# A change to a kernel

A Trainium2 kernel in raw Bass. Each change is traced through the code before it is run; then its result is given, and at the end why.

## The inputs

From the reference program:

~~~python
D_MODEL = 1024
BATCH = 1
SEQ = 512
DEPTH = 1
HEAD_DIM = 64
ATTN_HEADS = 8
ATTN_W = ATTN_HEADS * HEAD_DIM
CONV_W = 256
MEM_HEADS = 4
MEM_W = MEM_HEADS * HEAD_DIM
MIX_W = ATTN_W + CONV_W + MEM_W
N_MEM = 256
DILATED_PATTERNS = ((128, 1), (512, 4), (2048, 16))
ROPE_THETA = 500000.0
ROT_DIM = HEAD_DIM // 4
CONV_K = 31
FFN_CONV_K = 3
D_FF = 2816
IN_COLS = 3 * ATTN_W + 2 * CONV_W + MEM_W
SPLITS = (ATTN_W, 2 * ATTN_W, 3 * ATTN_W, 3 * ATTN_W + 2 * CONV_W)
NORM_EPS = 1e-6
NEG_INF = -1e30
DEPTH_2 = 2
FOX_HEADS = 8
NSA_HEADS = 8
NSA_KV_HEADS = 2
NSA_GROUP = NSA_HEADS // NSA_KV_HEADS
CMP_BLOCK = 32
CMP_STRIDE = 16
CMP_HIDDEN = 4 * HEAD_DIM
SEL_BLOCK = 64
SEL_TOPK = 16
WINDOW = 512
Q_BLOCK = 128
ROPE_DIM = HEAD_DIM // 4
D_FF_2 = 4 * D_MODEL
RMS_EPS = 1e-6
FORGET_BIAS_INIT = 3.0
FORCE_SCORE = 1e6
NEG_BIG = -1e30
FOX_W = FOX_HEADS * HEAD_DIM
NSA_W = NSA_HEADS * HEAD_DIM
KV_W = NSA_KV_HEADS * HEAD_DIM
D_IN = sum(SPLITS_2)
def setup_inputs(seed=0):
    out = dict(first_inputs(seed))
    for name, value in second_inputs(seed + 1).items():
        if name != "x":
            out[name + "_2"] = value
    return out
def setup_inputs(seed=0):
    import zlib
    import numpy as np
    out = dict(_drawn_inputs(seed))
    spreads = {}
    factors = {'mix_norm_g': 6.98,
     'mem_norm_g': 8.0,
     'q_norm_g': 8.0,
     'k_norm_g': 8.0,
     'mq_norm_g': 8.0,
     'mk_norm_g': 8.0,
     'conv_dw_b': 4.167,
     'conv_ln_g': 6.126,
     'conv_ln_b': 7.287,
     'ffn_norm_g': 3.717,
     'ffn_dw_b': 3.722,
     'norm_mix_2': 7.44,
     'b_forget_2': 5.378,
     'cmp_pos_2': 8.0,
     'cmp_b1_2': 8.0,
     'cmp_b2_2': 8.0,
     'norm_mlp_2': 3.831,
     'norm_final_2': 2.867}
    for name, (base, spread) in spreads.items():
        noise = np.random.default_rng([zlib.crc32(name.encode()), seed]).standard_normal(out[name].shape)
        drawn = base * np.exp(spread * noise) if base else spread * noise
        out[name] = __import__('jax').numpy.asarray(drawn.astype(out[name].dtype))
    for name, factor in factors.items():
        out[name] = (out[name] * factor).astype(out[name].dtype)
    return out
~~~

## The kernel

This version passes the check below. Parts that the changes do not touch are left out, as marked.

~~~python
import numpy as np
import concourse.bass as bass
from concourse import mybir
from contextlib import ExitStack
P = 128
S = 512
D = 1024
DC = D // P
HD = 64
NMEM = 256
CONV_K, CONV_W = 31, 256
HALO = CONV_K // 2
# ... lines 13 to 19 left out
RING = 3
B_IN1, B_OUT1, B_UP1, B_DOWN1 = 0, 22, 30, 74
DOWN1_BLOCKS = 3
B_L = B_DOWN1 + DC * DOWN1_BLOCKS
# ... lines 24 to 30 stand in the diff
_PAR = [("mix_g", 8), ("mem_g", 8), ("q_g", 1), ("k_g", 1), ("mq_g", 1), ("mk_g", 1), ("inv_freq", 1),
        ("eps", 1), ("eps64", 1), ("ffn_g", 8), ("conv_w", 2 * CONV_K), ("conv_b", 2), ("ln_g", 2), ("ln_b", 2), ("ffn_w", 44 * 3),
        ("ffn_b", 44), ("norm_final", 8)]
for _l in range(LAYERS):
# ... lines 35 to 41 left out
NPAR = _at
EARLY = PAR["ffn_g"][0]
def build(nc, xT, memT, positions, wstream, params, fconst, bconst, lncount, trig2, out):
# ... lines 45 to 48 left out
    with ctx:
        KIB = 1024
        base = 16512
        def at(name, shape, dtype, offset):
            return nc.alloc_sbuf_tensor_at(name, [P, *shape], dtype, offset=base + offset)
        def sem(name):
            return ctx.enter_context(nc.semaphore(name))
        w_raw = at("w_raw", [RING, 1024], f32, 0)
# ... lines 57 to 59 left out
        hn_hi = at("hn_hi", [DC, S], f32r, 52 * KIB)
        hn_lo = at("hn_lo", [DC, S], f32r, 68 * KIB)
        R = 84 * KIB
        T = R + 88 * KIB
# ... lines 64 to 67 left out
        km = at("km", [2, 2, NMEM], f32, R + 36 * KIB)
        vm = at("vm", [2, 256], f32, R + 40 * KIB)
        conv_in = at("conv_in", [2, S + 2 * HALO], f32, R + 42 * KIB)
        lnr = at("lnr", [S], f32, T + 12 * KIB)
# ... lines 72 to 77 stand in the diff
        srow = at("srow", [2, S], f32, R + 75 * KIB)
        vt1 = at("vt1", [2, S], f32, R + 75 * KIB)
        cos1 = at("cos1", [S], f32, R + 79 * KIB)
        sin1 = at("sin1", [S], f32, R + 81 * KIB)
        mem_x = at("mem_x", [DC, NMEM], f32, R)
        mn_hi = at("mn_hi", [DC, NMEM], f32r, R + 51 * KIB)
        mn_lo = at("mn_lo", [DC, NMEM], f32r, R + 59 * KIB)
        angle = at("angle", [3, S], f32, R + 8 * KIB)
        pos_i = at("pos_i", [S], dt.int32, R + 14 * KIB)
# ... lines 87 to 121 left out
        sq = at("sq", [2, S], f32, T)
        rt = at("rt", [S], f32, T + 4 * KIB)
        ri = at("ri", [S], f32, T + 6 * KIB)
        tmp = at("tmp", [3, S], f32, T + 8 * KIB)
        t1 = at("t1", [S], f32, T + 14 * KIB)
        acc = t1
# ... lines 128 to 135 left out
        Q = T + 16 * KIB
        par = at("par", [NPAR], f32, Q)
        Q += (NPAR * 4 + 31) // 32 * 32
        fc = at("fc", [5 * P + S + 32], f32, Q)
# ... lines 140 to 142 left out
        neg_g = at("neg_g", [2], f32, Q)
# ... lines 144 to 155 left out
        def pcol(name, i=0, n=1):
            a = PAR[name][0] + i
            return par[:, a:a + n]
        ps = [ctx.enter_context(nc.psum_tensor(f"bank{i}", [P, S], f32)) for i in range(8)]
        w_loaded = [sem(f"w_loaded{i}") for i in range(RING)]
        zero_set, w_rounded, w_split, blocks_done = sem("zero_set"), sem("w_rounded"), sem("w_split"), sem("blocks_done")
        x_loaded = [sem(f"x_loaded{n}") for n in range(4)]
        mem_loaded, par_loaded, mask_loaded, pos_loaded, lnc_loaded = (
# ... lines 164 to 170 stand in the diff
        act_took, dve_took, dve_chain, act_chain = (
            sem(n) for n in ("act_took", "dve_took", "dve_chain", "act_chain"))
        qk_sq, qk_sum, qk_var, qk_rt, qk_ri, qk_wide, qk_row, qk_raw, qk_final, rope_sum = (
            sem(n) for n in ("qk_sq", "qk_sum", "qk_var", "qk_rt", "qk_ri", "qk_wide", "qk_row", "qk_raw", "qk_final",
                             "rope_sum"))
        rotated, roped, v_turned, v_kept = sem("rotated"), sem("roped"), sem("v_turned"), sem("v_kept")
        trig_angle, trig_ready = sem("trig_angle"), sem("trig_ready")
        scored, row_min, row_exp, p_turned, p_kept, pv_done, o_kept = (
            sem(n) for n in ("scored", "row_min", "row_exp", "p_turned", "p_kept", "pv_done", "o_kept"))
        conv_taps, ln_sum, ln_centred, ln_sq, ln_rt, ln_full, ln_hi, ln_lo = (
            sem(n) for n in ("conv_taps", "ln_sum", "ln_centred", "ln_sq", "ln_rt", "ln_full", "ln_hi", "ln_lo"))
        o_turned, o_hi, o_lo = sem("o_turned"), sem("o_hi"), sem("o_lo")
        ff_lin, ff_silu, ff_full, ff_sq, ff_hi, ff_lo = (
            sem(n) for n in ("ff_lin", "ff_silu", "ff_full", "ff_sq", "ff_hi", "ff_lo"))
        mix_full, mix_rounded, mix_split = sem("mix_full"), sem("mix_rounded"), sem("mix_split")
        fg_turned, fg_abs, fg_exp, fg_log, fg_cum, fg_parts = (
            sem(n) for n in ("fg_turned", "fg_abs", "fg_exp", "fg_log", "fg_cum", "fg_parts"))
        cmp_full, cmp_out, cmp_biased, cmp_rot, cmp_kept = (
            sem(n) for n in ("cmp_full", "cmp_out", "cmp_biased", "cmp_rot", "cmp_kept"))
        c_scored, c_shift, c_exp, c_prob, c_turned, c_kept, c_pv, c_o = (
            sem(n) for n in ("c_scored", "c_shift", "c_exp", "c_prob", "c_turned", "c_kept", "c_pv", "c_o"))
        trig2_loaded, out_full, out_stored = sem("trig2_loaded"), sem("out_full"), sem("out_stored")
# ... lines 193 to 197 left out
        def tile(kind, i, block, n, bank=None):
# ... lines 199 to 202 left out
        IN1 = []
        for n, (kind, i) in enumerate(IN1_ORDER):
            IN1.append(tile(kind, i, B_IN1 + n, 1, n if n < 4 else (n - 4) % 3))
        QK = {t: e for e, t in enumerate(t for t in IN1 if tiles[t][0] in ("q", "k", "qm", "km"))}
        ROPE = {t: n for n, t in enumerate(t for t in IN1 if tiles[t][0] in ("q", "k"))}
# ... lines 208 to 210 left out
        OUT1 = [tile("add", m, B_OUT1 + m, 1) for m in range(DC)]
        UP1 = [tile(("fg", "fu")[i % 2], i // 2, B_UP1 + i, 1) for i in range(44)]
        DN1 = [tile("add", m, B_DOWN1 + DOWN1_BLOCKS * m, DOWN1_BLOCKS) for m in range(DC)]
# ... lines 214 to 218 left out
        for l in range(LAYERS):
# ... lines 220 to 230 left out
            for half in range(2):
                u = o + UPDOWN + 32 * half
                ph[f"up{half}"] = [tile("relu", i, u + i, 1) for i in range(16)]
                ph[f"down{half}"] = [tile("add", m, u + 16 + 2 * m, 2) for m in range(DC)]
            LIN.append(ph)
        def idx_of_rope(t):
            return tiles[t][1] + (4 if tiles[t][0] == "kr" else 0)
        def filled(t):
            return tiles[t][2] + tiles[t][3]
# ... lines 240 to 246 stand in the diff
            SCALED[t] = len(SCALED) + 1
        NORM_G = {0: "mix_g", 1: "mem_g", 2: "ffn_g", 3: "norm_mix0", 4: "norm_mlp0", 5: "norm_mix1",
                  6: "norm_mlp1", 7: "norm_final"}
        U1 = [("b1", h, t) for h in range(8) for t in range(TT)] + [("mem", h, t) for h in range(4) for t in range(TT)]
        UF = [("fox", h, t) for h in range(8) for t in range(TT)]
        UN = [(k, h, t) for k in ("sel", "win") for h in range(8) for t in range(TT)]
        units, FIRST = list(U1), {"b1": 0}
# ... lines 254 to 259 left out
        def width(u):
            kind, _, t = units[u][:3]
            return S if kind == "b1" else NMEM if kind == "mem" else P * (t + 1)
        def turn_bank(u1, c):
            return (u1 + c) % 3 if c < 3 else c
        LN_AT, TURN_AT = 33, (38, 40, 42, 44)
        LIN_OF = {FIRST["fox", l]: l for l in range(LAYERS)}
        RUNS = [(RING, B_L + TURNS), (B_L + TURNS + 24, B_L + LAYER_BLOCKS + TURNS),
                (B_L + LAYER_BLOCKS + TURNS + 24, NBLOCKS)]
# ... lines 269 to 279 stand in the diff
                    sp.wait_ge(blocks_done, b + (1 - RING))
                else:
                    sp.wait_ge(w_split, b + (1 - RING))
                sp.dma_start(w_raw[:, slot, :], wstream[b]).then_inc(w_loaded[slot], 16)
            for b0, b1 in RUNS:
                with sp.Fori(0, (b1 - b0) // RING) as turn:
                    for j in range(RING):
                        load((b0 + j) % RING, turn * RING + (b0 + j))
# ... lines 288 to 294 left out
        def _(pool):
            def split(slot, loads, b, first=False):
                pool.wait_ge(w_loaded[slot], loads * 16)
                if not first:
                    pool.wait_ge(blocks_done, b + (1 - RING))
                nc.gpsimd.tensor_tensor(w_hi[:, slot, :], w_raw[:, slot, :], zeros,
                                        ALU.add).then_inc(w_rounded, 1)
                pool.wait_ge(w_rounded, b + 1)
                nc.gpsimd.tensor_tensor(w_lo[:, slot, :], w_raw[:, slot, :], w_hi[:, slot, :].bitcast(f32),
                                        ALU.subtract).then_inc(w_split, 1)
# ... lines 305 to 309 left out
            for b0, b1 in RUNS:
# ... lines 311 to 315 left out
                if b1 < NBLOCKS:
                    with pool.Fori(0, 4) as turn:
                        for j in range(6):
                            slot, loads = (b1 + j) % RING, turn * 2 + ((b1 + j) // RING + 1)
                            if j in (0, 2):
                                pool.wait_ge(w_loaded[slot], loads * 16)
# ... lines 322 to 327 left out
        def _(pe):
            last_on_bank = {}
            def linear(t, hi, lo, cols_, chunks, ready=None, first_chunk=0, last=True, base=0, part=None):
                kind, i, block_, n, bank, _, _ = tiles[t]
                c0, c1 = part or (0, chunks)
                if c0 == 0:
                    if bank in last_on_bank:
                        pe.wait_ge(*took(last_on_bank[bank]))
                    last_on_bank[bank] = t
                for c in range(c0, c1):
                    b_, j = block_ + (c + base) // 8, (c + base) % 8
                    if j == 0 or c == 0:
                        pe.wait_ge(w_split, b_ + 1)
                    if ready is not None:
                        pe.wait_ge(ready[0], ready[1] + c + 1)
                    wh, wl = w_hi[:, b_ % RING, j * P:(j + 1) * P], w_lo[:, b_ % RING, j * P:(j + 1) * P]
                    a_h, a_l = hi[:, first_chunk + c, 0:cols_], lo[:, first_chunk + c, 0:cols_]
                    nc.tensor.matmul(ps[bank][:, 0:cols_], wh, a_h, start=c == 0, stop=False)
                    nc.tensor.matmul(ps[bank][:, 0:cols_], wh, a_l, start=False, stop=False)
                    mm = nc.tensor.matmul(ps[bank][:, 0:cols_], wl, a_h, start=False, stop=c == chunks - 1)
                    if last and (j == 7 or c == chunks - 1):
                        mm.then_inc(blocks_done, 1)
            def linear_w1(t, half):
                kind, n, block_, _, bank, _, _ = tiles[t]
                if half == 0:
                    pe.wait_ge(*took(last_on_bank[bank]))
# ... lines 354 to 362 left out
            def norm_mean(n, cols_=S):
                last = (DC - 1) % 2
                for part in range(2):
                    if part == 0:
                        pe.wait_ge(norm_acc, (DC - 2) * (n + 1))
                        if n == 1:
                            pe.wait_ge(rs_kept, 1)
                        elif n == 2:
                            pe.wait_ge(qk_final, len(QK))
                        elif n > 2:
# ... lines 373 to 379 stand in the diff
                mm.then_inc(norm_sum, 1)
            def norm_spread(n, cols_=S):
                pe.wait_ge(norm_ri, max(n, 1))
                for t in range(cols_ // P):
                    col = ri[:, t:t + 1]
# ... lines 385 to 403 left out
            def rotate(n, src, cols_=S):
                if 0 < n <= len(ROPE):
                    pe.wait_ge(rope_sum, n)
                elif n:
                    pe.wait_ge(roped, n - len(ROPE))
                nc.tensor.matmul(ps[5][:, 0:cols_], rot, src, start=True, stop=True).then_inc(rotated, 1)
# ... lines 410 to 413 left out
            def attend(u0, u1, gates_from=None, gate_tiles=()):
                for i in range(u0, u1 + 4):
                    if i < u1:
                        kind, h, t = units[i][:3]
                        bank, w = ps[i % 3], width(i)
                        if kind == "b1":
                            q_, k_ = q1[:, h // 2, t * P:(t + 1) * P], k1[:, h // 2, h % 2, :]
                        elif kind == "mem":
                            q_, k_ = qm[:, h // 2, t * P:(t + 1) * P], km[:, h // 2, h % 2, :]
                        elif kind == "fox":
                            q_, k_ = qa[:, h // 2, t * P:(t + 1) * P], ka[:, h // 2, h % 2, 0:w]
                        else:
# ... lines 426 to 431 stand in the diff
                        if kind == "fox":
                            nc.tensor.matmul(bank[:, 0:w], headsel[0:96, h, :], c3[0:96, 0:w], start=False, stop=False)
                        if not plain:
                            mm = nc.tensor.matmul(bank[:, t * P:w], identb, causal, start=False, stop=True)
# ... lines 436 to 499 left out
            def compressed(u0, n):
                t, step = n // 8, n % 8
                done = TT * LIN_OF[u0] + t
                if step == 1:
                    if t == 0:
                        pe.wait_ge(cmp_kept, 2 * (LIN_OF[u0] + 1))
                        pe.wait_ge(*took(last_on_bank[3]))
# ... lines 507 to 533 left out
            for i in range(len(IN1) + 2):
                if i < len(IN1):
                    t = IN1[i]
                    if tiles[t][0] in ("km", "vm"):
                        linear(t, mn_hi, mn_lo, NMEM, DC, (norm_lo, DC) if tiles[t][:2] == ("km", 0) else None)
# ... lines 539 to 552 stand in the diff
                    w = tokens(t)
                    if t in QK:
                        pe.wait_ge(qk_sq, QK[t] + 1)
                        if QK[t]:
                            pe.wait_ge(qk_var, QK[t])
                        for c in range(w // P):
                            mm = nc.tensor.matmul(ps[4][:, 2 * c:2 * c + 2], sq[:, QK[t] % 2, c * P:(c + 1) * P],
                                                  headmean[:, 0:P:HD], start=True, stop=True)
                        mm.then_inc(qk_sum, 1)
                    if t in ROPE:
                        pe.wait_ge(qk_raw, QK[t] + 1)
                        rotate(ROPE[t], tmp[:, ROPE[t] % 2, :])
                    if t in TURNED:
                        pe.wait_ge(*took(t))
                        if TURNED[t]:
                            pe.wait_ge(v_kept, TURNED[t])
                        turn_tile(vt1[:, TURNED[t] % 2, :], 6, w // P).then_inc(v_turned, 1)
                if 0 <= i - 2 < len(IN1) and IN1[i - 2] in QK:
                    t = IN1[i - 2]
                    e = QK[t]
# ... lines 573 to 583 stand in the diff
            turn_outputs(4, [o1[:, :, c * P:(c + 1) * P] for c in (4, 5)])
            pe.wait_ge(o_lo, 4)
            linear(OUT1[0], mix_hi, mix_lo, S, DC, part=(0, 4))
            pe.wait_ge(ln_lo, 2)
            pe.wait_ge(o_lo, 6)
            linear(OUT1[0], mix_hi, mix_lo, S, DC, part=(4, DC))
            for t in OUT1[1:]:
                linear(t, mix_hi, mix_lo, S, DC)
# ... lines 592 to 597 left out
            for l in range(LAYERS):
                ph = LIN[l]
                jobs = ph["in"]
                for i in range(len(jobs) + 2):
# ... lines 602 to 613 left out
                    if 0 <= i - 1 < len(jobs):
# ... lines 615 to 620 left out
                        if kind == "v":
                            pe.wait_ge(*took(t))
                            pe.wait_ge(v_kept, v_done)
                            turn_tile(sq[:, v_done % 2, :], 6, TT).then_inc(v_turned, 1)
# ... lines 625 to 642 left out
                    if i == 18:
                        pe.wait_ge(cmp_biased, l + 1)
                        pe.wait_ge(roped, roped_n - len(ROPE))
                        nc.tensor.matmul(ps[5][:, 0:2 * NCMP], rot, t1[:, 0:2 * NCMP], start=True,
                                         stop=True).then_inc(cmp_rot, 1)
                    if i == 25:
                        pe.wait_ge(*took(ph["cmp"][3]))
# ... lines 650 to 673 left out
                for half in range(2):
                    up = ph[f"up{half}"]
                    if half == 0:
                        linear_pair(up[0], up[1], (norm_lo, DC * (4 + 2 * l)), 4 + 2 * l)
                    for t in up[2 * (1 - half):]:
                        linear(t, hn_hi, hn_lo, S, DC)
                    for n, t in enumerate(ph[f"down{half}"]):
                        linear(t, hid_hi, hid_lo, S, 16, (ff_lo, 22 + 32 * l + 16 * half) if n == 0 else None)
            norm(7)
        @block.scalar
# ... lines 684 to 708 stand in the diff
                for c in range(DC):
                    act.wait_ge(dve_took, tiles[NORM_AFTER[n][c]][6])
                    if c >= 2:
                        act.wait_ge(norm_acc, (DC - 2) * n + max(c - 2, 1))
                    else:
                        act.wait_ge(norm_sum, n)
                    A(sq[:, c % 2, :], src[:, c, :], ACT.Square).then_inc(norm_sq, 1)
                act.wait_ge(norm_sum, n + 1)
                A(rt[:, 0:TT], ps[7][:, 0:TT], ACT.Sqrt, bias=pcol("eps")).then_inc(norm_rt, 1)
            def norm_ahead(n, ts_):
                for c in range(DC):
                    act.wait_ge(dve_took, tiles[ts_[c]][6])
                    A(hn_hi[:, c, :], x[:, c, :], ACT.Identity, scale=pcol(NORM_G[n], c)).then_inc(norm_hi, 1)
                    if c >= 2:
                        act.wait_ge(norm_acc, (DC - 2) * n + max(c - 2, 1))
                    else:
                        act.wait_ge(norm_sum, n)
                    A(sq[:, c % 2, :], x[:, c, :], ACT.Square).then_inc(norm_sq, 1)
                act.wait_ge(norm_sum, n + 1)
                A(rt[:, 0:TT], ps[7][:, 0:TT], ACT.Sqrt, bias=pcol("eps")).then_inc(norm_rt, 1)
                act.wait_ge(norm_row, n)
                A(rs[:, :], ps[7][:, :], ACT.Copy).then_inc(rs_kept, 1)
            def attend(u0, u1, gates_from=None, gate_tiles=()):
                for i in range(u0, u1 + 2):
# ... lines 733 to 737 left out
                    if g is not None and g >= 0 and (i - gates_from) % 4 == 0:
                        act.wait_ge(*took(gate_tiles[g]))
# ... lines 740 to 751 left out
            def between1(i):
                if i == LN_AT + 2:
                    for c in range(2):
                        act.wait_ge(ln_centred, c + 1)
                        A(sqc[:, c, :], conv_acc[:, c, :], ACT.Square).then_inc(ln_sq, 1)
                if i == LN_AT + 4:
                    act.wait_ge(ln_sum, 2)
                    A(lnr[:, :], ps[3][:, :], ACT.Sqrt, bias=pcol("eps")).then_inc(ln_rt, 1)
# ... lines 760 to 775 left out
                        act.wait_ge(c_pv, done)
                    A(cprobT[:, :], ps[3][:, 0:256], ACT.Copy).then_inc(c_kept, 1)
            def keep_turned(n0, dests, banks):
                for n, d in enumerate(dests):
# ... lines 780 to 793 stand in the diff
                if i < len(IN1):
                    t = IN1[i]
                    kind, idx, _, _, bank = tiles[t][:5]
                    w = tokens(t)
                    if kind == "gg":
                        act.wait_ge(rs_applied, SCALED[t])
                        if idx:
                            act.wait_ge(*took(IN1[0]))
                        A(tmp[:, 2, :], ps[bank][:, :], ACT.Sigmoid).then_inc(act_took, 1)
                    elif t in QK:
                        e = QK[t]
# ... lines 805 to 812 stand in the diff
                                act.wait_ge(rotated, ROPE[t] - 1)
                            A(tmp[:, ROPE[t] % 2, :], ps[bank][:, :], ACT.Identity,
                              scale=neg_g[:, 0:1] if kind == "q" else pcol("k_g")).then_inc(qk_raw, 1)
                        elif kind == "qm":
                            A(qm[:, idx, :], ps[bank][:, :], ACT.Identity, scale=neg_g[:, 1:2]).then_inc(qk_raw, 1)
                        else:
                            g_ = PAR["mk_g"][0]
                            A(km[0:64, idx, 0, :], ps[bank][0:64, 0:w], ACT.Identity, scale=par[0:64, g_:g_ + 1])
                            A(km[64:128, idx, 1, :], ps[bank][64:128, 0:w], ACT.Identity,
                              scale=par[64:128, g_:g_ + 1]).then_inc(qk_raw, 1)
# ... lines 823 to 825 left out
                    elif t in TURNED:
# ... lines 827 to 829 left out
                        A(vt1[:, TURNED[t] % 2, 0:w], ps[bank][:, 0:w], ACT.Copy).then_inc(act_took, 1)
                if 1 <= i:
# ... lines 832 to 834 left out
                    if t in QK:
# ... lines 836 to 843 left out
                        else:
                            act.wait_ge(*took(IN1[2]))
# ... lines 846 to 848 left out
                    if t in TURNED:
                        act.wait_ge(v_turned, TURNED[t] + 1)
                        if TURNED[t] == 0:
                            act.wait_ge(norm_cols, 1)
# ... lines 853 to 885 left out
            for l in range(LAYERS):
# ... lines 887 to 890 left out
                for i in range(len(jobs) + 1):
                    if i < len(jobs):
                        t = jobs[i]
                        kind, idx, _, _, bank = tiles[t][:5]
# ... lines 895 to 945 left out
                for half in range(2):
                    for i, t in enumerate(ph[f"up{half}"]):
                        n = 22 + 32 * l + 16 * half + i
                        act.wait_ge(*took(t))
# ... lines 950 to 952 left out
                        A(sq[:, n % 2, :], tmp[:, n % 3, :], ACT.Square).then_inc(ff_sq, 1)
                        act.wait_ge(ff_sq, n - 21)
                        A(hid_hi[:, i, :], sq[:, n % 2, :], ACT.Copy).then_inc(ff_hi, 1)
# ... lines 956 to 961 left out
        def _(dve):
            V = nc.vector
            chain = [0]
            def link(ins):
                chain[0] += 1
                ins.then_inc(dve_chain, 1)
                dve.wait_ge(dve_chain, chain[0])
            def norm_add(n, c, cols_=S):
# ... lines 970 to 977 stand in the diff
            def scale(t):
                dve.wait_ge(blocks_done, filled(t))
                bank = ps[tiles[t][4]]
                V.tensor_tensor(bank[:, :], bank[:, :], rs[:, :], ALU.mult).then_inc(rs_applied, 1)
            def norm(n, src):
                norm_inverse(n)
# ... lines 984 to 987 left out
            def norm_low(n, src, hi, lo):
                for c in range(DC):
                    dve.wait_ge(norm_hi, DC * n + c + 1)
                    V.scalar_tensor_tensor(out=lo[:, c, :], in0=src[:, c, :], scalar=pcol(NORM_G[n], c),
                                           in1=hi[:, c, :].bitcast(f32), op0=ALU.mult, op1=ALU.subtract).then_inc(norm_lo, 1)
            def norm_columns(n, cols_=S):
                a, b = (0, TT) if n == 0 else (TT, TT + cols_ // P)
                dve.wait_ge(norm_rt, n + 1)
                V.tensor_scalar(cols[:, 3, a:b], ps[7][:, 0:b - a], EPS, EPS, ALU.add, ALU.mult)
                V.reciprocal(cols[:, 2, a:b], rt[:, 0:b - a]).then_inc(norm_cols, 1)
            taps = [0]
            def conv_tap():
                n = taps[0]
                if n == 2 * CONV_K:
                    return
                taps[0] += 1
                c, k = n // CONV_K, n % CONV_K
                src, w = conv_in[:, c, k:k + S], pcol("conv_w", c * CONV_K + k)
# ... lines 1006 to 1012 stand in the diff
                    ins = V.scalar_tensor_tensor(out=conv_acc[:, 0, :] if c == 0 and k == CONV_K - 1 else run, in0=src,
                                                 scalar=w, in1=run, op0=ALU.mult, op1=ALU.add)
                ins.then_inc(conv_taps, 1)
            def between1(i):
                if i < LN_AT:
                    conv_tap()
                if i == LN_AT + 1:
                    dve.wait_ge(ln_sum, 1)
                    for c in range(2):
                        V.tensor_tensor(conv_acc[:, c, :], conv_acc[:, c, :], ps[3][:, :], ALU.subtract).then_inc(ln_centred, 1)
# ... lines 1023 to 1028 left out
                if i - 1 in TURN_AT:
                    c = TURN_AT.index(i - 1)
                    dve.wait_ge(o_hi, c + 1)
                    V.tensor_tensor(mix_lo[:, c, :], ps[3][:, :], mix_hi[:, c, :].bitcast(f32),
                                    ALU.subtract).then_inc(o_lo, 1)
            def compressed(u0, n):
                t, step = n // 8, n % 8
                done = TT * LIN_OF[u0] + t
                if step == 1:
# ... lines 1038 to 1042 left out
                    V.tensor_tensor(crow[:, 0:8 * NCMP].rearrange("p (h n) -> p h n", h=8), sc, mnb,
                                    ALU.subtract).then_inc(c_shift, 1)
# ... lines 1045 to 1104 left out
            def keep_turned(n0, pairs, banks):
                for n, (hi, lo) in enumerate(pairs):
                    dve.wait_ge(o_hi, n0 + n + 1)
                    V.tensor_tensor(lo, ps[banks[n]][:, :], hi.bitcast(f32), ALU.subtract).then_inc(o_lo, 1)
            def add_residual(ts_, n=None):
                for m, t in enumerate(ts_):
                    dve.wait_ge(blocks_done, filled(t))
                    V.tensor_tensor(x[:, m, :], ps[tiles[t][4]][:, :], x[:, m, :], ALU.add).then_inc(dve_took, 1)
                    if n is not None and 2 <= m < DC - 1:
                        norm_add(n, m - 1)
                    if n is not None and n < 7:
                        dve.wait_ge(norm_hi, DC * n + m + 1)
                        V.scalar_tensor_tensor(out=hn_lo[:, m, :], in0=x[:, m, :], scalar=pcol(NORM_G[n], m),
                                               in1=hn_hi[:, m, :].bitcast(f32), op0=ALU.mult,
                                               op1=ALU.subtract).then_inc(norm_lo, 1)
# ... lines 1120 to 1125 stand in the diff
            TWO_PI = 2 * np.pi
            C1 = 6.28125
            C2 = float(np.float32(np.round((TWO_PI - C1) * 2 ** 21) / 2 ** 21))
            C3 = TWO_PI - C1 - C2
            MAGIC = 12582912.0
            PI = 3.1415925
            ang, turns, red = (angle[:, i, :] for i in range(3))
            link(V.tensor_copy(pos_f[:, :], pos_i[:, :]))
            link(V.tensor_scalar(ang, pos_f[:, :], pcol("inv_freq"), None, ALU.mult))
            link(V.tensor_scalar(turns, ang, 1.0 / TWO_PI, MAGIC, ALU.mult, ALU.add))
# ... lines 1136 to 1153 stand in the diff
            V.memset(km[0:64, :, 1, :], 0.0)
            dve.wait_ge(rs_kept, 1)
            for i in range(len(IN1) + 2):
                if i == 3:
                    dve.wait_ge(mem_loaded, 16)
                    norm_low(1, mem_x, mn_hi, mn_lo)
                    for c in range(1, DC - 1):
                        norm_add(1, c, NMEM)
                if i == 4:
# ... lines 1163 to 1169 stand in the diff
                    scale(IN1[i - 1])
                    scale(IN1[i])
                    dve.wait_ge(*took(IN1[i]))
                    dve.wait_ge(rs_applied, SCALED[IN1[i]])
                    V.tensor_tensor(conv_in[:, c, HALO:HALO + S], ps[tiles[IN1[i - 1]][4]][:, :], tmp[:, 2, :],
                                    ALU.mult).then_inc(dve_took, 1)
# ... lines 1176 to 1181 stand in the diff
                    dve.wait_ge(qk_sum, e + 1)
                    if e >= 2:
                        dve.wait_ge(qk_wide, e - 1)
                    V.tensor_tensor(cols[:, 0, half].rearrange("p (t h) -> p t h", h=2),
                                    ps[4][:, 0:n8].rearrange("p (t h) -> p t h", h=2),
                                    bass.AP(extra.tensor, extra.offset, [extra.ap[0], [1, n8 // 2], [0, 2]]),
                                    ALU.add).then_inc(qk_var, 1)
# ... lines 1189 to 1192 left out
                                                scalar=64.0 if kind in ("q", "qm") else 1.0, in1=cols[:, 1, half],
                                                op0=ALU.mult, op1=ALU.mult))
                    link(V.scalar_tensor_tensor(out=cols[:, 0, tall], in0=cols[:, 0, tall], scalar=-0.5,
# ... lines 1196 to 1213 stand in the diff
                    e, w = QK[t], tokens(t)
                    dve.wait_ge(qk_row, e + 1)
                    if t in ROPE:
                        n = ROPE[t]
                        part = (t1, ri)[n % 2]
                        dve.wait_ge(rope_sum, n + 1)
                        if kind == "q":
                            V.tensor_tensor(q1[:, idx, :], ps[7][:, :], part[:, :], ALU.mult).then_inc(qk_final, 1)
                        else:
                            V.tensor_tensor(k1[0:64, idx, 0, :], ps[7][0:64, :], part[0:64, :], ALU.mult)
                            V.tensor_tensor(k1[64:128, idx, 1, :], ps[7][64:128, :], part[64:128, :],
                                            ALU.mult).then_inc(qk_final, 1)
                    elif kind == "qm":
                        dve.wait_ge(qk_raw, e + 1)
                        V.tensor_tensor(qm[:, idx, :], ps[7][:, :], qm[:, idx, :], ALU.mult).then_inc(qk_final, 1)
                    else:
                        dve.wait_ge(qk_raw, e + 1)
# ... lines 1231 to 1236 stand in the diff
                dve.wait_ge(ln_hi, c + 1)
                V.tensor_tensor(mix_lo[:, 4 + c, :], lny[:, c, :], mix_hi[:, 4 + c, :].bitcast(f32),
                                ALU.subtract).then_inc(ln_lo, 1)
            keep_turned(4, [(mix_hi[:, c, :], mix_lo[:, c, :]) for c in (6, 7)], (4, 5))
            add_residual(OUT1, 2)
            norm_inverse(2)
            dve.wait_ge(rs_kept, 2)
            for j in range(22 + 1):
                for k in range(2):
# ... lines 1246 to 1248 left out
                    if p_ >= 0 and k == 0:
                        dve.wait_ge(*took(UP1[2 * p_ + 1]))
# ... lines 1251 to 1253 left out
                    if p_ >= 0 and k == 1:
                        dve.wait_ge(ff_full, p_ + 1)
                        dve.wait_ge(ff_hi, p_ + 1)
                        V.tensor_tensor(hid1_lo[:, p_, :], tmp[:, p_ % 3, :], hid1_hi[:, p_, :].bitcast(f32),
                                        ALU.subtract).then_inc(ff_lo, 1)
                    if j < 22:
# ... lines 1260 to 1264 left out
                        V.scalar_tensor_tensor(out=y[:, 0:S - 1], in0=src[:, 1:S], scalar=pcol("ffn_w", 3 * ch + 2),
                                               in1=y[:, 0:S - 1], op0=ALU.mult, op1=ALU.add).then_inc(dve_took, 1)
            add_residual(DN1, 3)
            roped_n, turned = len(ROPE), 6
            for l in range(LAYERS):
# ... lines 1270 to 1284 left out
                for i in range(len(jobs) + 2):
# ... lines 1286 to 1347 left out
                    if 0 <= i - 2 < len(jobs) and tiles[jobs[i - 2]][0] in ("qr", "kr"):
                        t = jobs[i - 2]
                        kind, idx, _, _, bank = tiles[t][:5]
# ... lines 1351 to 1432 left out
    at = {"ga": (glu, 0, 256), "gg": (glu, 128, 256), "q": (w, 0, P), "k": (w, 512, P), "v": (w, 1024, P),
          "qm": (w, 2048, P), "km": (kvm, 0, P), "vm": (kvm, 256, P)}
    out = []
    for kind, n in IN1_ORDER:
# ... lines 1437 to 1463 left out
def _params(i):
    f = np.float32
    par = np.zeros((P, NPAR), f)
    def put(name, a):
        at, w = PAR[name]
# ... lines 1469 to 1506 left out
def _constants():
# ... lines 1508 to 1519 left out
    fconst = np.concatenate([np.eye(P, dtype=f), rot, headmean, np.full((P, P), 1 / D, f),
# ... lines 1521 to 1527 left out
        for part in (0, 32, 64):
# ... lines 1529 to 1541 left out
def kernel(**inputs):
# ... lines 1543 to 1545 left out
    fconst, bconst, lnc, trig2 = _constants()
# ... lines 1547 to 1559 left out
~~~

## The check

Each version is built for the chip and then run in the instruction-level simulator with its race detector on. The run must end, and the outputs must be finite and agree with the reference within bounds. A version can fail by a data race, a semaphore race, a deadlock, NaN or inf, wrong values, a read of memory that it has not written, or a refusal by the build. The simulator fills memory that was never written with NaN and refuses most reads of bytes that still belong to an earlier tile.

## Change 1, to the kernel above

~~~diff
--- before.py
+++ after.py
@@ -24,7 +24,7 @@
 IN1_ORDER = [("ga", 0), ("gg", 0), ("ga", 1), ("gg", 1), ("v", 0), ("q", 0), ("k", 0), ("v", 1), ("q", 1), ("k", 1),
              ("km", 0), ("q", 2), ("k", 2), ("km", 1), ("q", 3), ("k", 3), ("vm", 0), ("qm", 0), ("v", 2), ("qm", 1),
              ("vm", 1), ("v", 3)]
-IN1_TAPS = [0] * 4 + [2] * 18 + [0]
+IN1_TAPS = {5: 4, 8: 3, 11: 3, 14: 3, 17: 5, 18: 3, 19: 5, 20: 3, 21: 4}
 IN2, TURNS, GATES, BOTH, OUT2, UPDOWN = 0, 7, 31, 47, 55, 63
 LAYER_BLOCKS = UPDOWN + 64
 NBLOCKS = B_L + LAYERS * LAYER_BLOCKS
@@ -72,6 +72,8 @@
         lni = at("lni", [S], f32, T + 14 * KIB)
         sqc = at("sqc", [2, S], f32, R + 63 * KIB)
         lny = at("lny", [2, S], f32, R + 83 * KIB)
+        sqm = at("sqm", [2, NMEM], f32, R + 83 * KIB)
+        accm = at("accm", [NMEM], f32, R + 85 * KIB)
         conv_acc = at("conv_acc", [2, S], f32, R + 47 * KIB)
         o1 = at("o1", [TT, 768], f32, R + 51 * KIB)
         lnc = at("lnc", [TT, S], f32, R + 67 * KIB)
@@ -164,7 +166,7 @@
             sem(n) for n in ("mem_loaded", "par_loaded", "mask_loaded", "pos_loaded", "lnc_loaded"))
         norm_sq, norm_sum, norm_rt, norm_hi, norm_lo = (
             sem(n) for n in ("norm_sq", "norm_sum", "norm_rt", "norm_hi", "norm_lo"))
-        par_early, norm_cols = sem("par_early"), sem("norm_cols")
+        par_early, fc_loaded, norm_cols = sem("par_early"), sem("fc_loaded"), sem("norm_cols")
         norm_acc, norm_ri, norm_row = sem("norm_acc"), sem("norm_ri"), sem("norm_row")
         csc_kept, trig_scaled = sem("csc_kept"), sem("trig_scaled")
         rs_kept, rs_applied, rope_in, gated = sem("rs_kept"), sem("rs_applied"), sem("rope_in"), sem("gated")
@@ -240,7 +242,7 @@
         def took(t):
             return (act_took if tiles[t][5] == "act" else dve_took), tiles[t][6]
         def first_sq(c):
-            return sq[:, 0, :] if c == 0 else sq[:, 1, :] if c == DC - 1 else ps[4 + c % 2][:, :]
+            return sq[:, 0, :] if c == 0 else sq[:, 1, :] if c == DC - 1 else ps[6 + c % 2][:, :]
         NORM_AFTER = {2: OUT1, 3: DN1, 4: LIN[0]["out"], 5: LIN[0]["down1"], 6: LIN[1]["out"], 7: LIN[1]["down1"]}
         SCALED = {}
         for t in IN1[0:4] + UP1 + [t for ph in LIN for t in ph["in"] if tiles[t][0] in ("gate", "kz", "cmp", "v")]:
@@ -269,11 +271,11 @@
         block = ctx.enter_context(nc.Block())
         @block.sync
         def _(sp):
-            for n, s in ((None, 0), (0, None), (1, None), (None, 1), (2, None), (3, None), (None, 2)):
-                if s is None:
-                    sp.dma_start(x[:, 2 * n:2 * n + 2, :], xT[:, 2 * n:2 * n + 2, :]).then_inc(x_loaded[n], 16)
-                else:
-                    sp.dma_start(w_raw[:, s, :], wstream[s]).then_inc(w_loaded[s], 16)
+            sp.dma_start(w_raw[:, 0, :], wstream[0]).then_inc(w_loaded[0], 16)
+            for n in range(4):
+                sp.dma_start(x[:, 2 * n:2 * n + 2, :], xT[:, 2 * n:2 * n + 2, :]).then_inc(x_loaded[n], 16)
+            for s in range(1, RING):
+                sp.dma_start(w_raw[:, s, :], wstream[s]).then_inc(w_loaded[s], 16)
             sp.dma_start(mem_x[:, :, :], memT).then_inc(mem_loaded, 16)
             def load(slot, b, unsplit_before=False):
                 if unsplit_before:
@@ -373,7 +375,7 @@
                             pe.wait_ge(rs_kept, n - 1)
                     else:
                         pe.wait_ge(norm_sq, DC * (n + 1))
-                    src = sq[:, last, :] if part else acc[:, :]
+                    src = (sq if n != 1 else sqm)[:, last, :] if part else (acc if n != 1 else accm)[:, :]
                     for t in range(cols_ // P):
                         mm = nc.tensor.matmul(ps[7][:, t:t + 1], src[:, t * P:(t + 1) * P], mean1024[:, 0:1],
                                               start=part == t == 0, stop=part == 1 and t == cols_ // P - 1)
@@ -426,6 +428,8 @@
                             q_ = qb[:, h % 4, t * P:(t + 1) * P]
                             k_ = ksw[:, 0 if kind == "sel" else 1, h // 4, 0:w]
                         plain = kind in ("b1", "mem")
+                        if units[i] == ("mem", 0, 0):
+                            pe.wait_ge(qk_final, len(QK))
                         if i - u0 < 3 and gates_from is not None:
                             pe.wait_ge(*took(last_on_bank[i % 3]))
                         mm = nc.tensor.matmul(bank[:, 0:w], q_, k_, start=True, stop=plain)
@@ -539,14 +543,15 @@
                     elif i == 0:
                         linear(t, hn_hi, hn_lo, S, DC, (norm_lo, 0))
                     elif i == 2:
-                        linear(t, hn_hi, hn_lo, S, DC, part=(0, 4))
-                        pe.wait_ge(par_loaded, 32)
+                        linear(t, hn_hi, hn_lo, S, DC, part=(0, 2))
+                        pe.wait_ge(fc_loaded, 16)
                         norm_mean(0)
-                        linear(t, hn_hi, hn_lo, S, DC, part=(4, DC))
+                        linear(t, hn_hi, hn_lo, S, DC, part=(2, 6))
                         norm_spread(0)
+                        linear(t, hn_hi, hn_lo, S, DC, part=(6, DC))
                     else:
                         linear(t, hn_hi, hn_lo, S, DC)
-                        if i == 4:
+                        if i == 6:
                             norm_mean(1, NMEM)
                 if 0 <= i - 1 < len(IN1):
                     t = IN1[i - 1]
@@ -573,11 +578,13 @@
                     pe.wait_ge(qk_wide, e + 1)
                     if e:
                         pe.wait_ge(qk_final, e)
+                    else:
+                        pe.wait_ge(norm_cols, 2)
                     turn_tile(tmp[:, 2, :], 7, tokens(t) // P).then_inc(qk_row, 1)
             for bank in range(3):
                 pe.wait_ge(*took(last_on_bank[bank]))
             pe.wait_ge(v_kept, len(TURNED))
-            pe.wait_ge(qk_final, len(QK))
+            pe.wait_ge(qk_final, QK[IN1[15]] + 1)
             attend(0, len(U1))
             pe.wait_ge(p_kept, len(U1))
             pe.wait_ge(o_kept, len(U1))
@@ -684,25 +691,22 @@
         def _(act):
             A = nc.scalar.activation
             act.dma_start(par[:, 0:EARLY], params[:, 0:EARLY]).then_inc(par_early, 16)
-            act.dma_start(pos_i[:, :], positions.to_broadcast([P, S])).then_inc(pos_loaded, 16)
-            act.dma_start(fc[:, :], fconst).then_inc(par_loaded, 16)
-            act.dma_start(par[:, EARLY:], params[:, EARLY:]).then_inc(par_loaded, 16)
-            def norm_first(n, src, hi, cols_=S):
+            act.dma_start(fc[:, :], fconst).then_inc(fc_loaded, 16)
+            def norm_first(n, src, hi):
                 for c in range(DC):
                     if n == 0 and c % 2 == 0:
                         act.wait_ge(x_loaded[c // 2], 16)
                     if n == 0 and c == 0:
                         act.wait_ge(par_early, 16)
                     A(hi[:, c, :], src[:, c, :], ACT.Identity, scale=pcol(NORM_G[n], c)).then_inc(norm_hi, 1)
+            def norm_first_squares(n, src):
                 for c in range(DC):
                     if n == 0 and c >= 3:
                         act.wait_ge(norm_acc, c - 2)
                     elif n and c >= 2:
                         act.wait_ge(norm_acc, (DC - 2) * n + max(c - 2, 1))
-                    elif n:
-                        act.wait_ge(norm_sum, n)
-                    d = first_sq(c) if n == 0 else sq[:, c % 2, 0:cols_]
-                    A(d, src[:, c, :], ACT.Square).then_inc(norm_sq, 1)
+                    A(first_sq(c) if n == 0 else sqm[:, c % 2, :], src[:, c, :], ACT.Square).then_inc(norm_sq, 1)
+            def norm_first_root(n, cols_=S):
                 act.wait_ge(norm_sum, n + 1)
                 A(rt[:, 0:cols_ // P], ps[7][:, 0:cols_ // P], ACT.Sqrt, bias=pcol("eps")).then_inc(norm_rt, 1)
             def norm(n, src):
@@ -780,14 +784,23 @@
                     act.wait_ge(o_turned, n0 + n + 1)
                     A(d, ps[banks[n]][:, :], ACT.Copy).then_inc(o_hi, 1)
             norm_first(0, x, hn_hi)
+            act.dma_start(pos_i[:, :], positions.to_broadcast([P, S])).then_inc(pos_loaded, 16)
+            act.dma_start(par[:, EARLY:], params[:, EARLY:]).then_inc(par_loaded, 16)
+            norm_first_squares(0, x)
+            norm_first_root(0)
             act.wait_ge(norm_row, 1)
             A(rs[:, :], ps[7][:, :], ACT.Copy).then_inc(rs_kept, 1)
             act.dma_start(lnc[:, :, :], lncount).then_inc(lnc_loaded, 16)
             act.dma_start(bc[:, :], bconst).then_inc(mask_loaded, 16)
-            act.wait_ge(mem_loaded, 16)
             for i in range(len(IN1) + 1):
-                if i == 3:
-                    norm_first(1, mem_x, mn_hi, NMEM)
+                if i == 2:
+                    act.wait_ge(mem_loaded, 16)
+                    norm_first(1, mem_x, mn_hi)
+                if i == 4:
+                    norm_first_squares(1, mem_x)
+                if i == 6:
+                    norm_first_root(1, NMEM)
+                if i == 4:
                     act.wait_ge(trig_angle, 1)
                     A(sin1[:, :], angle[:, 0, :], ACT.Sin).then_inc(trig_ready, 1)
                     A(cos1[:, :], angle[:, 1, :], ACT.Sin).then_inc(trig_ready, 1)
@@ -805,8 +818,6 @@
                         act.wait_ge(blocks_done, filled(t))
                         if e >= 2:
                             act.wait_ge(qk_sum, e - 1)
-                        else:
-                            act.wait_ge(norm_sum, 2)
                         A(sq[:, e % 2, 0:w], ps[bank][:, 0:w], ACT.Square).then_inc(qk_sq, 1)
                         if t in ROPE:
                             if ROPE[t] >= 2:
@@ -970,8 +981,9 @@
                 dve.wait_ge(norm_sq, DC * n + c + 1)
                 if c > 1:
                     dve.wait_ge(norm_acc, (DC - 2) * n + c - 1)
-                V.tensor_tensor(acc[:, 0:cols_], sq[:, 0, 0:cols_] if c == 1 else acc[:, 0:cols_],
-                                first_sq(c) if n == 0 else sq[:, c % 2, 0:cols_], ALU.add).then_inc(norm_acc, 1)
+                run, q_ = (accm, sqm) if n == 1 else (acc, sq)
+                V.tensor_tensor(run[:, 0:cols_], q_[:, 0, 0:cols_] if c == 1 else run[:, 0:cols_],
+                                first_sq(c) if n == 0 else q_[:, c % 2, 0:cols_], ALU.add).then_inc(norm_acc, 1)
             def norm_inverse(n, cols_=S):
                 dve.wait_ge(norm_rt, n + 1)
                 V.reciprocal(ri[:, 0:cols_ // P], rt[:, 0:cols_ // P]).then_inc(norm_ri, 1)
@@ -1006,7 +1018,7 @@
                 run = ps[3][:, :] if c == 0 else conv_acc[:, 1, :]
                 if k == 0:
                     dve.wait_ge(*took(IN1[2 * c]))
-                    dve.wait_ge(par_loaded, 32)
+                    dve.wait_ge(par_loaded, 16)
                     ins = V.tensor_scalar(run, src, w, pcol("conv_b", c), ALU.mult, ALU.add)
                 else:
                     dve.wait_ge(conv_taps, n)
@@ -1120,6 +1132,19 @@
                     if n is not None and m == DC - 1:
                         norm_add(n, m - 1)
             dve.wait_ge(par_early, 16)
+            for c in range(DC):
+                gx = ps[4 + c % 2][:, :]
+                if c % 2 == 0:
+                    dve.wait_ge(x_loaded[c // 2], 16)
+                if c >= 2:
+                    dve.wait_ge(norm_lo, c - 1)
+                link(V.tensor_scalar(gx, x[:, c, :], pcol("mix_g", c), None, ALU.mult))
+                dve.wait_ge(norm_hi, c + 1)
+                V.tensor_tensor(hn_lo[:, c, :], gx, hn_hi[:, c, :].bitcast(f32), ALU.subtract).then_inc(norm_lo, 1)
+            for c in range(1, DC - 1):
+                norm_add(0, c)
+            norm_columns(0)
+            norm_inverse(0)
             dve.wait_ge(pos_loaded, 16)
             V.tensor_scalar(neg_g[:, 0:1], pcol("q_g"), -1.0, None, ALU.mult)
             V.tensor_scalar(neg_g[:, 1:2], pcol("mq_g"), -1.0, None, ALU.mult)
@@ -1136,18 +1161,11 @@
             link(V.tensor_scalar(turns, turns, -MAGIC, None, ALU.add))
             for c_ in (C1, C2, C3):
                 link(V.scalar_tensor_tensor(out=ang, in0=turns, scalar=-c_, in1=ang, op0=ALU.mult, op1=ALU.add))
-            for n in range(4):
-                dve.wait_ge(x_loaded[n], 16)
-            norm_low(0, x, hn_hi, hn_lo)
-            for c in range(1, DC - 1):
-                norm_add(0, c)
             link(V.tensor_scalar(turns, ang, np.pi / 2, None, ALU.add))
             link(V.tensor_scalar(red, turns, PI, -TWO_PI, ALU.is_gt, ALU.mult))
             link(V.tensor_tensor(turns, turns, red, ALU.add))
             link(V.tensor_scalar(turns, turns, PI, -PI, ALU.min, ALU.max))
             V.tensor_scalar(ang, ang, PI, -PI, ALU.min, ALU.max).then_inc(trig_angle, 1)
-            norm_columns(0)
-            norm_inverse(0)
             V.memset(conv_in[:, :, 0:HALO], 0.0)
             V.memset(conv_in[:, :, HALO + S:], 0.0)
             V.memset(km[64:128, :, 0, :], 0.0)
@@ -1163,7 +1181,7 @@
                     dve.wait_ge(trig_ready, 2)
                     V.memset(k1[64:128, :, 0, :], 0.0)
                     link(V.memset(k1[0:64, :, 1, :], 0.0))
-                if i == 5:
+                if i == 7:
                     norm_columns(1, NMEM)
                 if i < len(IN1) and tiles[IN1[i]][0] == "gg":
                     c = tiles[IN1[i]][1]
@@ -1176,6 +1194,16 @@
                 if 0 <= i - 1 < len(IN1) and IN1[i - 1] in QK:
                     t = IN1[i - 1]
                     kind, idx, _, _, bank = tiles[t][:5]
+                    if t in ROPE:
+                        n = ROPE[t]
+                        part = (t1, ri)[n % 2]
+                        dve.wait_ge(rotated, n + 1)
+                        V.scalar_tensor_tensor(out=part[:, :], in0=ps[bank][:, :],
+                                               scalar=neg_g[:, 0:1] if kind == "q" else pcol("k_g"), in1=cos1[:, :],
+                                               op0=ALU.mult, op1=ALU.mult).then_inc(dve_took, 1)
+                        link(V.tensor_tensor(ps[5][:, :], ps[5][:, :], sin1[:, :], ALU.mult))
+                        dve.wait_ge(*took(t))
+                        V.tensor_tensor(part[:, :], ps[5][:, :], part[:, :], ALU.add).then_inc(rope_sum, 1)
                     e, n8 = QK[t], 2 * tokens(t) // P
                     half = slice(8 * (e % 2), 8 * (e % 2) + n8)
                     extra = cols[:, 3, TT:TT + 2] if kind == "km" else cols[:, 3, 0:TT]
@@ -1196,18 +1224,6 @@
                                                 in1=cols[:, 1, half], op0=ALU.mult, op1=ALU.mult))
                     V.scalar_tensor_tensor(out=cols[:, 1, half], in0=cols[:, 0, tall], scalar=1.5, in1=cols[:, 1, half],
                                            op0=ALU.add, op1=ALU.mult).then_inc(qk_ri, 1)
-                    if t in ROPE:
-                        n = ROPE[t]
-                        part = (t1, ri)[n % 2]
-                        dve.wait_ge(rotated, n + 1)
-                        V.scalar_tensor_tensor(out=part[:, :], in0=ps[bank][:, :],
-                                               scalar=neg_g[:, 0:1] if kind == "q" else pcol("k_g"), in1=cos1[:, :],
-                                               op0=ALU.mult, op1=ALU.mult).then_inc(dve_took, 1)
-                        link(V.tensor_tensor(ps[5][:, :], ps[5][:, :], sin1[:, :], ALU.mult))
-                        dve.wait_ge(*took(t))
-                        V.tensor_tensor(part[:, :], ps[5][:, :], part[:, :], ALU.add).then_inc(rope_sum, 1)
-                for _ in range(IN1_TAPS[i] if i < len(IN1_TAPS) else 0):
-                    conv_tap()
                 if 0 <= i - 2 < len(IN1) and IN1[i - 2] in QK:
                     t = IN1[i - 2]
                     kind, idx = tiles[t][:2]
@@ -1231,6 +1247,8 @@
                         V.tensor_tensor(km[0:64, idx, 0, :], ps[7][0:64, 0:w], km[0:64, idx, 0, :], ALU.mult)
                         V.tensor_tensor(km[64:128, idx, 1, :], ps[7][64:128, 0:w], km[64:128, idx, 1, :],
                                         ALU.mult).then_inc(qk_final, 1)
+                for _ in range(IN1_TAPS.get(i, 0)):
+                    conv_tap()
             dve.wait_ge(lnc_loaded, 16)
             attend(0, len(U1))
             for c in range(2):
~~~

### Trace

1. The hunks in order.
 - `IN1_TAPS` becomes a dict of taps per trip.
 - New SBUF tiles: `sqm` (2 KiB at R+83 KiB) and `accm` (1 KiB at R+85 KiB).
 - New semaphore `fc_loaded`; `par_loaded` loses one producer.
 - `first_sq` moves from banks 4/5 to banks 6/7.
 - Sync queue: load order of `w_raw` and `x`.
 - PE `norm_mean`: for n = 1 it reads `sqm` and `accm`.
 - PE `attend`: `qk_final` wait moved to unit ("mem",0,0).
 - PE IN1 loop: `norm_mean(0)` and `norm_spread(0)` placed differently; `norm_mean(1)` goes from i 4 to 6; the first `qk_row` waits `norm_cols` 2; the wait before `attend` is lowered.
 - ACT: `norm_first` is split into three functions; two DMAs move; for n = 1 the calls sit at i 2, 4 and 6; the `norm_sum` 2 wait before `sq` is removed.
 - DVE: `norm_add` buffers; `par_loaded` 32 becomes 16; a new `hn_lo` loop through banks 4/5; n = 0 work is hoisted; `norm_columns(1)` goes from 5 to 7; the rope block and the taps move within a trip.

2. Taps. The dict values sum to 4+3+3+3+5+3+5+3+4 = 33, against 2*18 = 36 before. The 33 `between1` calls (i < `LN_AT`) make 66 against 62 needed, and `conv_tap` returns at 62. The first tap is at i = 5, after both GLU halves at i = 1 and 3. Closed.

3. New tiles. `sin1` ends at R+83 KiB. `lny` is the printed alias of `sqm` and `accm` (R+83 to R+87 KiB), and its use belongs to the layer norm near `LN_AT`, after the IN1 loop. `sqm` is written by the ACT squares before `norm_add` reads it, since `dve.wait_ge(norm_sq, DC * n + c + 1)` precedes each add. `accm` is first written at c = 1 from `q_[:, 0]`. The definitions on lines 64 to 67 are left out, so no further overlap is judged.

4. Does the first norm collide on a bank? ACT writes c = 1 to bank 7, c = 2 to bank 6, and c = 3 to bank 7 after `norm_acc` 1, which means DVE has read c = 1. c = 4 waits for 2 and c = 5 for 3. The PE mean into bank 7 waits `norm_acc` 6 for part 0, so the last read (c = 6) is done. DVE's `gx` uses banks 4 and 5 alone; `if c >= 2: dve.wait_ge(norm_lo, c - 1)` protects reuse, and `link` orders the write before the subtract. No conflict here.

5. DMA counts. `par_loaded` now receives one 16 (`par[:, EARLY:]`), and the printed wait asks for 16. `fc_loaded` receives 16 and the PE waits 16 before `mean1024`. `par_early` is waited on by both ACT and DVE before `mix_g`. These agree.

6. Does the first norm advance? DVE: for each c, wait `norm_hi` c+1, then `norm_lo` c+1. ACT's `norm_first(0)` raises `norm_hi` to 8 with waits on x and `par_early` only, then the squares follow. DVE then does `norm_add(0, 1..6)`, and `norm_acc` reaches 6. PE gives `norm_sum` 1, ACT `norm_rt` 1, DVE `norm_ri`. PE `norm_spread(0)` leads to `norm_row`, and ACT copies `rs` for `rs_kept` 1. PE reaches the mean in trip i = 2 after tiles 0, 1 and a quarter of tile 2, in banks 0, 1 and 2; these are first uses of the banks. DVE meanwhile does the trig steps, raises `trig_angle`, and passes `rs_kept`. This part advances.

7. The IN1 trips, DVE against ACT.
 ACT i = 0: ga, no printed action. i = 1 is gg 0: `act.wait_ge(rs_applied, SCALED[t])`. `SCALED` numbers `IN1[0:4]` as 1 to 4, so this waits for 2. DVE trip i = 1 runs `scale(IN1[0])` and `scale(IN1[1])`, so `rs_applied` is 2. ACT writes the sigmoid and DVE finishes GLU 0.
 ACT i = 2: `act.wait_ge(mem_loaded, 16)`, `norm_first(1, mem_x, mn_hi)`: `norm_hi` goes 8 to 16. No squares are made here; `norm_sq` stays at 8.

8. Trip i = 3. `IN1_ORDER[3]` is ("gg", 1).
 DVE begins its trip with the unchanged block `if i == 3:`. `norm_low(1, mem_x, mn_hi, mn_lo)` needs `norm_hi` 9 to 16, which is met. Next come `for c in range(1, DC - 1): norm_add(1, c, NMEM)`. The first call waits `norm_sq >= DC * 1 + 1 + 1 = 10`.
 ACT trip i = 3: the first statements now test i == 2, 4 and 6, so none applies. Then the gg branch waits `rs_applied` >= `SCALED[IN1[3]]` = 4, with the counter at 2.

9. Question: can anything else raise either counter? `norm_sq` 9 and above comes first from `norm_first_squares(1, mem_x)`, which ACT calls at i == 4, after the gg wait of i = 3 in ACT's own program. The other producers, `norm` and `norm_ahead`, come later still on ACT. `rs_applied` is raised in `scale` on DVE; `scale(IN1[2])` and `scale(IN1[3])` stand in the gg branch of DVE trip 3, below the `norm_add` loop. The PE cannot supply either: its printed matmuls raise `blocks_done`, not these. Engine programs run in order here, and the Trainium skill states VectorE and ScalarE queues are strict FIFO, so neither can go past its wait.

10. Test whether the i == 3 block was moved by the diff. The hunk ending with `V.memset(km[64:128, :, 0, :], 0.0)` and the next, starting at `dve.wait_ge(trig_ready, 2)`, both carry a line offset of +18, and the block lies between them in the printed version. It is unchanged. In the earlier version ACT ran the whole `norm_first(1)`, squares included, at the top of its trip 3, ahead of the gg wait, so the cycle did not exist.

11. Remaining places, briefly. `qk_final` lowered to `QK[IN1[15]] + 1` covers the q and k tiles through ("k",3), and the mem units wait for the full count. The `norm_cols` 2 wait before the first `qk_row` is meant to keep bank 7 apart from the second mean; it is never reached.

12. Weighing. The cycle of step 8 is independent of timing: DVE waits for `norm_sq` 10, which ACT gives only in trip 4, and ACT waits for `rs_applied` 4, which DVE gives only after that wait. No earlier fault was found in the start-up path. The forecast is a hang in the IN1 loop, with the PE and the rest stalling behind it.

Verdict before the run: it deadlocks (chance of passing: 3 in 100).

### Result

The version deadlocked.

~~~text
DeadlockException: Deadlock detected!
simulate(): machine quiescent with 15 timeline(s) still parked — deadlock:
  Core 0: ACT waits for DVE, DVE waits for ACT.
  The program has branches, so an instruction said to be still to come may never run.
  Core 0: ACT is stuck at I-12647 (EventSemaphore, just before kernel.py:815): rs_applied (Sem130) is 2 and must be >= 4. DVE I-15062 (TensorTensor, kernel.py:993) would add 1, but comes 11 instructions after I-15045, where DVE is stuck; 71 more instructions would add to it.
  Core 0: DVE is stuck at I-15045 (TensorTensor, kernel.py:985): norm_sq (Sem116) is 8 and must be >= 10. ACT I-12649 (Activation, kernel.py:708) would add 1, but comes 2 instructions after I-12647, where ACT is stuck; 55 more instructions would add to it.
  Core 0: SP is stuck at I-18946 (FusedRegOps, just before kernel.py:285): w_split (Sem105) is 9 an
~~~

## Trying a fix

Step 8 found this cycle: ACT's gg wait needs `rs_applied` 4 against 2, while DVE's `norm_add(1, 1, NMEM)` needs `norm_sq` 10 against 8. The repair puts the adds in DVE trip 4, beside ACT's squares and before `trig_ready`; `norm_low` stays in trip 3.

~~~diff
--- before.py
+++ after.py
@@ -1176,7 +1176,7 @@
                     dve.wait_ge(mem_loaded, 16)
                     norm_low(1, mem_x, mn_hi, mn_lo)
+                if i == 4:
                     for c in range(1, DC - 1):
                         norm_add(1, c, NMEM)
-                if i == 4:
                     dve.wait_ge(trig_ready, 2)
                     V.memset(k1[64:128, :, 0, :], 0.0)
~~~

DVE trip 3 now reaches `scale(IN1[3])`, so ACT leaves its gg wait and makes the squares in trip 4. Squares and adds alternate until `norm_acc` is 12 and `norm_sq` is 16; both come before the sine exchange, and the mean follows in PE trip 6. No tile, bank or count changes. The risk left is a race later in the IN1 loop, around bank 7, the moved rope block or a left-out line, that the hang hid. Chance of passing: 86 in 100.

The patched version passed the check.

The pass confirms that moving the DVE adds to trip 4 ends the circular wait; it shows nothing of a chip, on which the patched version was not run. The patch cures the fault with no new wait and keeps ACT's split of the second norm. It gives up the adds' place in DVE trip 3, ahead of the second GLU half. Below the `scale` calls of that trip would be another place for them, untested.

## Why change 1 failed

Two engines that run in program order hang when each waits for an increment that the other makes only after its own wait. The rule comes from the code's own waits and the order of each engine's program. The Trainium skill calls the ScalarE and VectorE queues strict FIFO, so a chip would hang too (not run). Before the change, the whole `norm_first(1, mem_x, mn_hi, NMEM)`, squares included, ran at the top of ACT trip 3, before the gg wait.

The trace in hindsight. The forecast was right, and steps 8 and 9 decided it.

Step 10 is false in "both carry a line offset of +18": the first of the two hunks starts at 1136 against 1161, an offset of +25, and only leaves +18 after losing seven lines. The conclusion that the block between them is unchanged still holds. Step 9 is too narrow in "its printed matmuls raise `blocks_done`": printed matmuls also raise `norm_sum`, `qk_sum` and `rotated`, though none raises `norm_sq` or `rs_applied`, so its conclusion stands.

Step 3 left further overlaps of the new tiles unjudged because of left-out lines. The trace named no second fault, and the patched version bears out the tap counts, bank use and DMA counts only as far as the simulator checks them.

To carry over. When a producer is moved later in one engine's program, find the place at which another engine consumes it. Then check whether any wait the producer's engine now meets first is released only after that consumer.
